# A change to a kernel

A Trainium2 kernel in raw Bass. Each change is traced through the code before it is run; then its result is given, and at the end why.

## The inputs

From the reference program:

~~~python
D_MODEL = 1024
BATCH = 1
SEQ = 256
DEPTH = 2
CTX_LEN = 256
GRID_W = 64
N_BRANCH = 4
BRANCH_W = D_MODEL // 2
RET_HEADS = 4
RET_DH = BRANCH_W // RET_HEADS
RET_CHUNK = 128
SC_KERNEL = 3
CF_KERNEL = 31
ATT_HEADS = 8
ATT_KV_HEADS = 2
ATT_DH = BRANCH_W // ATT_HEADS
ATT_KV_W = ATT_KV_HEADS * ATT_DH
ATT_BLOCK = 128
WINDOW = 128
ROPE_BASE = 10000.0
ROPE_AXIS_FREQS = ATT_DH // 4
EPS = 1e-6
NEG_INF = -1e30
IN_NAMES = ('ret_q', 'ret_k', 'ret_v', 'ret_z',
            'sc_b', 'sc_c', 'sc_x', 'sc_z',
            'cf_glu', 'cf_z',
            'att_q', 'att_k', 'att_v', 'att_z',
            'merge_gates')
IN_SIZES = (BRANCH_W, BRANCH_W, BRANCH_W, BRANCH_W,
            BRANCH_W, BRANCH_W, BRANCH_W, BRANCH_W,
            2 * BRANCH_W, BRANCH_W,
            BRANCH_W, ATT_KV_W, ATT_KV_W, BRANCH_W,
            N_BRANCH * D_MODEL)
IN_TOTAL = sum(IN_SIZES)
N_MIXERS = 2
N_A = (DEPTH + 1) // 2
N_B = DEPTH // 2
D_RNN = D_MODEL
RG_BLOCKS = 4
def setup_inputs(seed=0):
    out = dict(first_inputs(seed))
    for name, value in second_inputs(seed + 1).items():
        if name != "x":
            out[name + "_2"] = value
    return out
def setup_inputs(seed=0):
    import zlib
    import numpy as np
    out = dict(_drawn_inputs(seed))
    spreads = {}
    factors = {'cf_conv_b': 6.894,
     'cf_ln_b': 8.0,
     'att_sink': 8.0,
     'ffn_conv_b_2': 7.082,
     'rg_conv_b_2': 4.303,
     'rg_ba_2': 48.635,
     'rg_bx_2': 22.341,
     'gla_b_alpha_2': 8.0}
    for name, (base, spread) in spreads.items():
        noise = np.random.default_rng([zlib.crc32(name.encode()), seed]).standard_normal(out[name].shape)
        drawn = base * np.exp(spread * noise) if base else spread * noise
        out[name] = jnp.asarray(drawn.astype(out[name].dtype))
    for name, factor in factors.items():
        out[name] = (out[name] * factor).astype(out[name].dtype)
    return out
~~~

## The kernel

This version passes the check below. Parts that the changes do not touch are left out, as marked.

~~~python
from contextlib import ExitStack
import numpy as np
import concourse.bass as bass
from concourse import mybir
F32 = mybir.dt.float32
F32R = mybir.dt.float32r
ACT = mybir.ActivationFunctionType
ALU = mybir.AluOpType
AX_X = mybir.AxisListType.X
P = 128
D = 1024
KT = D // P
S = 256
ST = S // P
BW = 512
BT = BW // P
# ... lines 17 to 20 left out
SC_K, CF_K, FF_K, RG_K = 3, 31, 3, 4
# ... lines 22 to 33 left out
PLAIN = 2
AHEAD = 3
GROUP = 3
BEHIND = 3
SLAB = 2048
BANKS = 8
LATE_N = S + 2
OFF = 48
LATE_IN = 8
ADDED = 6
IN_STAGE, IN_MODS, IN_AT = "in", (4, 4, 4, 3, 3, 3, 3), (4, 5, 6, 7, 7, 8, 9)
EARLY_GATES = 4
IN_COL = dict(ret_q=0, ret_k=512, ret_v=1024, ret_z=1536, sc_b=2048, sc_c=2560, sc_x=3072, sc_z=3584,
              cf_a=4096, cf_g=4608, cf_z=5120, att_q=5632, att_kv=6144, att_z=6400, gates=6912)
BRANCHES = dict(ret=0, sc=1, cf=2, att=3)
MERGE_ORDER = ("sc", "ret", "att", "cf")
PARAMS = dict(norm_w=2 * 8, gn_w=2 * 4, sc_w=2 * 4 * SC_K, cf_w=2 * 4 * CF_K, cf_b=2 * 4, ln_w=2 * 4, ln_b=2 * 4,
              sink=2 * 8, b_mod=2 * 24, fin_w=8, decay=16, lam=8, c_vec=24,
              ada_b=2 * 48, norm_g=2 * 4 * 8, ff_w=2 * FF_K * 44, ff_b=2 * 44,
# ... lines 53 to 59 stand in the diff
LATE = len(LEVELS) * HALF
def offsets(sizes):
    at, out = 0, {}
    for name, n in sizes.items():
        out[name] = (at, n)
        at += n
    return out, at
PARAM_AT, N_PARAM = offsets(PARAMS)
TABLE_AT, N_TABLE = offsets(TABLES)
class Steps:
    def __init__(self, sem, known):
        self.sem, self.known, self.n, self.now = sem, known, 0, {}
    def does(self, *names):
        self.n += 1
        for name in names:
            assert name not in self.now, name
            self.now[name] = self.n
        return self.sem, 1
    def did(self, name):
        if name in self.now:
            return self.sem, self.now[name]
        return self.sem, (self.known[name] if self.known is not None else 1)
def program(nc, io, counts):
    ctx = ExitStack()
    with ctx:
        def sbuf(name, cols, dtype=F32):
            return ctx.enter_context(nc.sbuf_tensor(name, [P, cols], dtype))
        def sem(name):
            return ctx.enter_context(nc.semaphore(name))
        counts = counts or dict(tensor=None, vector=None, scalar=None)
        tensor = Steps(sem("tensor_done"), counts["tensor"])
        vector = Steps(sem("vector_done"), counts["vector"])
        scalar = Steps(sem("scalar_done"), counts["scalar"])
        def emptied(name):
# ... lines 94 to 96 left out
            return vector.sem, 1
        def used(slab):
            for e in (vector, tensor):
                if "used " + slab in (e.known or {}):
                    return e.did("used " + slab)
            return vector.sem, 1
# ... lines 103 to 111 stand in the diff
        xT = sbuf("xT", KT * 2 * S)[:].rearrange("p (t s) -> p t s", t=KT)
        h_parts = [sbuf(n, KT * (2 * S + 16), F32R)[:].rearrange("p (t s) -> p t s", t=KT) for n in ("h_hi", "h_lo")]
        h_flat = [h.rearrange("p t s -> p (t s)") for h in h_parts]
        def tiles_of(h, cols):
            return h[:, OFF:OFF + KT * cols].rearrange("p (t s) -> p t s", t=KT)
# ... lines 117 to 120 left out
        both_hi, both_lo = (h.rearrange("p t s -> p (t s)")[:, 0:KT * 2 * S].rearrange("p (t s) -> p t s", t=KT)
# ... lines 122 to 127 left out
        def param(name, *dims):
            at, n = PARAM_AT[name]
            ap = params[:, at:at + n]
            if len(dims) == 1:
                return ap.rearrange("p (a b) -> p a b", a=dims[0])
            if len(dims) == 2:
                return ap.rearrange("p (a b c) -> p a b c", a=dims[0], b=dims[1])
            if len(dims) == 3:
                return ap.rearrange("p (a b c d) -> p a b c d", a=dims[0], b=dims[1], c=dims[2])
            return ap
        def table(name):
            at, n = TABLE_AT[name]
            return tables[:, at:at + n]
        ident, ones, turn = table("ident"), table("ones"), table("turn")
# ... lines 142 to 145 left out
        c_rows = shapes.rearrange("p (v n) -> p v n", v=2)
        at = TABLE_AT["ahead"][0]
# ... lines 148 to 150 left out
        with nc.sbuf_tensor("arena", [P, arena_cols], F32) as arena:
            pass
        arena_r = sbuf("arena_r", arena_cols, F32R)
        def carve(at, *dims):
# ... lines 155 to 178 left out
        branch = dict(ret=ret_o, sc=s_br, cf=f_br, att=att_o)
        def merged_part(l, lo, k):
            if l:
                at = (0, 6400)[k // 4] + OFF + 2 * S * (k % 4) + S * lo
                return arena_r[:, at:at + S]
            if k < 6:
                at = (0, 2304, 6400)[k // 2] + 4 * S * (k % 2) + 2 * S * lo
# ... lines 186 to 196 left out
        def branch_part(l, lo, b, t):
            if l:
                at = 16704 + OFF + 2 * S * t + S * lo
# ... lines 200 to 204 left out
            return att_o[:, n, S:2 * S]
        def gate_at(l, m):
# ... lines 207 to 215 stand in the diff
        lv = carve(0, 8, GLA_H * S)
        gla_o = carve(4096, ST, D)
        gq, gk, la, le, gg = (carve(8192 + 1024 * i, GLA_H, S) for i in range(5))
        lprod, lsum = carve(10240, len(LEVELS), HALF), carve(10240 + LATE, HALF)
        r_sil = carve(11264, ST, D)
# ... lines 221 to 241 left out
        c2_row = sbuf("c2_row", D)[:]
# ... lines 243 to 246 left out
        csil = small[:, 32:56].rearrange("p (t v) -> p t v", t=KT)
# ... lines 248 to 256 left out
        mod1 = [mods[:, 48 * l:48 * l + 48].rearrange("p (n v) -> p n v", v=2) for l in range(2)]
# ... lines 258 to 310 left out
        def bank(name):
            return psum[bank_at[name] % BANKS]
        stream, w_units, unit_of = [], [], {}
        def by_rows(w):
            return w.rearrange("(t p) n -> p t n", p=P)
        def cols(name, w, c0, n=256):
# ... lines 317 to 339 left out
            split_cols(f"w {name} {l}.{i}", tiles, io["w_in"][l], IN_COL[name] + 256 * i, run)
# ... lines 341 to 442 left out
        def side_tiles(l):
# ... lines 444 to 446 left out
            first, mid = (2, (1, 3)) if l == 0 else (2 * BT, (1,))
            rest = names[first + len(mid):]
            steps = (1 + (l == 0)) * 2 * BT + 1
            in_step = [rest[len(rest) * i // steps:len(rest) * (i + 1) // steps] for i in range(steps)]
# ... lines 451 to 460 stand in the diff
            return ring[n % RING][:, 0:a * b].rearrange("p (a b) -> p a b", a=a)
        def landed(n):
            return slab_landed[n % RING], 16 * (n // RING + 1)
        block = ctx.enter_context(nc.Block())
        @block.tensor
        def _(pe):
            state_ = dict(bank=0, layer=0)
            def take(name):
                n = slab_of[name]
                pe.wait_ge(*landed(n))
                return slot_of(n)
            def open_bank(name):
                n = state_["bank"]
                state_["bank"] += 1
                bank_at[name] = n
                if n >= BANKS:
                    pe.wait_ge(*emptied(order[n - BANKS]))
                order.append(name)
                return psum[n % BANKS]
            order = []
            def keep_clock(n):
                b = state_["bank"]
                if b >= BANKS:
                    pe.wait_ge(*emptied(order[b - BANKS]))
                for _ in range(n):
                    pe.matmul(psum[b % BANKS][:, 0:S], ones, tables[:, 0:S], start=True, stop=True)
            def tile(name, w, c0, rhs, n, free=None):
                out = open_bank(name)
                nk = w.shape[1]
                for k in range(nk):
                    m = pe.matmul(out[:, 0:n], w[:, k, c0:c0 + P], rhs(k), start=k == 0, stop=k == nk - 1)
                m.then_inc(*tensor.does("filled " + name, *([f"used {free}"] if free else [])))
            def unit(name):
                u = unit_of[name]
                pe.wait_ge(*scalar.did(f"hi {u}"))
                pe.wait_ge(*vector.did(f"lo {u}"))
                return w_hi[u % PARTS], w_lo[u % PARTS], f"used unit {u}"
            def tokens(views):
                return lambda k, n: views[state_["layer"]][:, k, 0:n]
            def three_products(out, ws, k, hi, lo, start, stop):
                pe.matmul(out, ws[0][:, k, :], hi, start=start, stop=False)
                pe.matmul(out, ws[0][:, k, :], lo, start=False, stop=False)
                return pe.matmul(out, ws[1][:, k, :], hi, start=False, stop=stop)
            def both_parts(name):
                def ready(k):
                    pe.wait_ge(*scalar.did(f"hi {name}.{k}"))
                    pe.wait_ge(*vector.did(f"lo {name}.{k}"))
                return ready
# ... lines 509 to 528 left out
            def project_group(names, n, ready, hi=tokens(in_hi), lo=tokens(in_lo), before=None, behind=0):
                opened = {}
                def products(name, k):
                    if name not in opened:
                        opened[name] = unit(name), open_bank(name)
                    w, out = opened[name]
                    m = three_products(out[:, 0:n], w, k, hi(k, n), lo(k, n), k == 0, k == KT - 1)
                    if k == KT - 1:
                        m.then_inc(*tensor.does("filled " + name, w[2]))
                first, third = (names[:-1], names[-1:]) if behind else (names, [])
# ... lines 539 to 546 left out
                for k in range(KT - behind, KT):
                    for name in third:
                        products(name, k)
            def turn_tokens(name, src, tiles):
                pe.wait_ge(*scalar.did("rows " + name))
                out = open_bank("turned " + name)
# ... lines 553 to 571 stand in the diff
                    pe.wait_ge(*scalar.did(f"sq {name}.{k}"))
                    m = pe.matmul(out[:, 0:n], ones_pp, squares(name, k, n), start=k == 0, stop=k == tiles - 1)
                    m.then_inc(*tensor.does(f"summed {name}.{k}", *(["filled " + name] if k == tiles - 1 else [])))
            def added_sums(name, n):
                out = open_bank(name)
# ... lines 577 to 584 left out
            pe.wait_ge(*scalar.did("csil"))
            for l in range(2):
# ... lines 587 to 589 left out
                if l == 0:
                    pe.wait_ge(early_landed, 16)
# ... lines 592 to 617 stand in the diff
                else:
                    def last_sum(k):
                        if k == KT // 2:
                            added_sums("n1 1", 2 * S)
                    late = (lambda k, n: x1_hi[:, k, :]), (lambda k, n: x1_lo[:, k, :])
                    pe.wait_ge(*scalar.did("shift hi n1 1"))
                    pe.wait_ge(*vector.did("shift lo n1 1"))
# ... lines 625 to 643 left out
                first, in_ret, in_step = side_tiles(l)
# ... lines 645 to 678 left out
                def ret_out(hd, g):
# ... lines 680 to 686 left out
                    for t in range(ST):
                        rows = out[:, P * t:P * t + P]
# ... lines 689 to 825 left out
                def products(c, k, t):
                    if c == len(slabs):
                        slabs.append(take(f"w rgo {c}"))
                        outs.append([open_bank(f"rows {tag}.{c}.{i}") for i in range(ST)])
                    m = pe.matmul(outs[c][t][:, 0:2 * P], xc[:, k, P * t:P * t + P], slabs[c][:, k, :],
                                  start=k == 0, stop=k == KT - 1)
                    if k == KT - 1:
                        m.then_inc(*tensor.does(f"filled rows {tag}.{c}.{t}", *([f"used w rgo {c}"] if t == ST - 1 else [])))
# ... lines 834 to 889 left out
            pe.wait_ge(*vector.did("shift lo n2 0"))
# ... lines 891 to 929 left out
            pe.wait_ge(late_landed, 32)
# ... lines 931 to 962 left out
            for n in range(GLA_H * ST):
# ... lines 964 to 970 left out
                for q in range(len(LEVELS)):
                    for h in range(2):
                        c = slice(sl.start + HALF * h, sl.start + HALF * h + HALF)
                        rows = slice(HALF * h, HALF * h + HALF)
# ... lines 975 to 1014 left out
            rows_out("gla", 0, [units[0:2], units[2:4]], y_part, both_parts("gla"), later_heads)
            rows_out("gla", 1, [row_units("y gla.1.", BLOCK_SLABS)], y_part)
            gain_rows("ffn 1")
            ffn(1)
        @block.sync
# ... lines 1020 to 1053 stand in the diff
                    sp.wait_ge(*scalar.did(f"q_dec 1.{HEADS - 1}"))
                    sp.dma_start(level, io["level"]).then_inc(late_landed, 16)
                    sp.dma_start(gla_a, io["gla_w_alpha_2"][0]).then_inc(late_landed, 16)
                if name == "w rga":
# ... lines 1058 to 1072 stand in the diff
                    sp.wait_ge(*scalar.did(f"q_dec 0.{HEADS - 1}"))
                    sp.dma_start(shapes, io["c_rows"][:, 0:2 * D]).then_inc(c_rows_landed, 16)
                if name == "w sc_c 1.0":
                    sp.wait_ge(*vector.did("mod 1.23"))
# ... lines 1077 to 1083 stand in the diff
                                                          else name.startswith("w branch"))))
                due += [(n, IN_STAGE, i, None) for i, at in enumerate(IN_AT) if at == n]
                if name.startswith("w out 0"):
# ... lines 1087 to 1089 left out
            for t in range(ST):
                for h in range(2):
                    sp.wait_ge(*vector.did(f"out row {t}.{h}"))
                    sp.dma_start(io["out"][P * t:P * t + P, 512 * h:512 * h + 512], y_rows(t)[:, 2 * h:2 * h + 2, :])\
                        .then_inc(out_landed, 16)
            sp.wait_ge(out_landed, 16 * 2 * ST)
        @block.scalar
        def _(act):
            def evacuate(name, dst, func=ACT.Copy, also=(), last=True, **kw):
                act.wait_ge(*tensor.did("filled " + name))
                names = list(also) + ([f"emptied {name}"] if last else [])
                src = bank(name)[0:dst.shape[0], 0:int(np.prod(dst.shape[1:]))]
                if len(dst.shape) == 3:
                    src = src.rearrange("p (a b) -> p a b", a=dst.shape[1])
                return nc.scalar.activation(dst, src, func, **kw)\
                    .then_inc(*scalar.does(*names))
            fed = dict(n=0)
            def split_to(last):
                while fed["n"] <= last:
                    u = fed["n"]
                    act.wait_ge(*landed(w_units[u][0]))
                    if u >= PARTS:
                        act.wait_ge(*tensor.did(f"used unit {u - PARTS}"))
                    src, hi, _ = unit_parts(u)
                    nc.scalar.activation(hi, src, ACT.Copy)\
                        .then_inc(*scalar.does(f"hi {u}"))
                    fed["n"] += 1
            def first_units(tile):
                split_to(unit_of[tile] + PARTS - 1)
            def late_parts(name, src, ready, gain, hi, k):
                act.wait_ge(*ready)
                nc.scalar.activation(hi[:, k, 2:LATE_N], src, ACT.Identity, scale=gain).then_inc(*scalar.does(f"hi {name}.{k}"))
            def shift_high(name, hi, shift):
                nc.scalar.activation(hi[:, :, 0:2], shift.unsqueeze(2).broadcast_to([P, KT, 2]), ACT.Copy)\
                    .then_inc(*scalar.does(f"shift hi {name}"))
            def square_tile(name, n, k, src, ready, read, **kw):
                act.wait_ge(*ready)
# ... lines 1127 to 1129 left out
            def late_evacuate(name, dst, func=ACT.Identity, also=()):
                act.wait_ge(*vector.did("scaled " + name))
                out = bank(name)
                nc.scalar.activation(dst, out[:, 2:LATE_N], func, bias=late_bias(name))\
                    .then_inc(*scalar.does(*also, f"emptied {name}"))
# ... lines 1135 to 1137 left out
            def square_all(name, n, tiles, src, ready=None, also=None):
                for k in range(tiles):
                    if ready:
                        act.wait_ge(*ready(k))
                    if k >= 4:
                        act.wait_ge(*tensor.did(f"summed {name}.{k - 4}"))
                    nc.scalar.activation(act_t[k % 4][:, 0:n], src(k), ACT.Square)\
                        .then_inc(*scalar.does(f"sq {name}.{k}"))
                    if also:
                        also(k)
            warmed = dict(n=0)
            def warm_sqrt(name):
                i = warmed["n"]
                nc.scalar.activation(warm[:, i:i + 1], eps, ACT.Sqrt).then_inc(*scalar.does(f"warm {name}"))
# ... lines 1152 to 1166 stand in the diff
                        before(k)
                    act.wait_ge(*vector.did(f"normed {name}.{k}"))
                    for g in groups:
                        a = nc.scalar.activation(hi[:, k, S * g:S * g + S], dve_t[k % 4][:, S * g:S * g + S],
# ... lines 1171 to 1183 stand in the diff
                    a = nc.scalar.activation(c_rows[:, v, :], c_rows[:, v, :], ACT.Silu)
# ... lines 1185 to 1216 stand in the diff
                def first_out(kind, n, late):
                    name = f"{kind} {l}.{n}"
                    freed, to, func, late_func = ("cx", 0, ACT.Copy, ACT.Identity) if kind == "sc_c" \
# ... lines 1220 to 1228 left out
                def normed_high(part, g, k):
                    act.wait_ge(*vector.did(f"normed {part}.{k}"))
                    nc.scalar.activation(h_hi[:, k, S * g:S * g + S], normed_at(g, k), ACT.Identity,
                                         bias=mod1[1][:, k, g:g + 1]).then_inc(*scalar.does(f"hi {part}.{k}"))
# ... lines 1233 to 1272 left out
                first, in_ret, in_step = side_tiles(l)
# ... lines 1274 to 1292 left out
                for n, (hd, g) in enumerate(units):
                    if n in in_ret:
                        side_out(in_ret[n])
                    if g == 0:
                        if hd >= 2:
                            act.wait_ge(*vector.did(f"q_wt {l}.{hd - 2}"))
                        for d in range(2):
                            a = nc.scalar.activation(act_t[hd % 2][:, S * d:S * d + S],
                                                     table("q_pos")[:, S * d:S * d + S], ACT.Exp,
                                                     scale=log_g[:, l, d, hd:hd + 1])
# ... lines 1303 to 1316 left out
                for i in range(len(att) + 1):
                    if i < len(att):
# ... lines 1319 to 1322 left out
                        for s in range(2):
# ... lines 1324 to 1326 left out
                            nc.scalar.activation(exps[o + s][:, 0:n], bank(name)[:, 0:n], ACT.Exp, scale=ATT_SCALE,
                                                 bias=soft_m[:, o + s:o + s + 1], accum_out=soft_s[:, o + s:o + s + 1])\
                                .then_inc(*scalar.does(f"att_e {l}.{i}.{s}", "emptied " + name))
# ... lines 1330 to 1339 left out
                def high_parts(b):
                    for t in range(BT):
                        act.wait_ge(*vector.did(f"branch {l}.{b}.{t}"))
# ... lines 1343 to 1665 left out
            def turned_high(n):
                act.wait_ge(*tensor.did(f"filled gla turned {n}"))
                nc.scalar.activation(y_hi[:, n, :], bank(f"gla turned {n}")[:, 0:S], ACT.Identity,
                                     scale=param("gla_g")[:, n % 2:n % 2 + 1]).then_inc(*scalar.does(f"hi gla.{n}"))
# ... lines 1670 to 1690 left out
            nc.scalar.activation(head_dev, head_sums, ACT.Sqrt, scale=1.0 / (2 * P), bias=eps).then_inc(*scalar.does("head dev"))
# ... lines 1692 to 1707 left out
        def _(dve):
            def step(ins, *names):
                ins.then_inc(*vector.does(*names))
            def after(name):
                dve.wait_ge(*vector.did(name))
            def filled(name):
                dve.wait_ge(*tensor.did("filled " + name))
            def settled():
                dve.wait_ge(vector.sem, vector.n)
# ... lines 1717 to 1721 left out
            def normed(name, groups, gain, shift, hi=h_hi, lo=h_lo):
                def tile(k):
                    if k >= 4:
                        after(f"lo {name}.{k - 4}")
                    for g in groups:
                        sl = slice(S * g, S * g + S)
                        ins = nc.vector.scalar_tensor_tensor(dve_t[k % 4][:, sl], xT[:, k, sl], gain(k, g),
                                                             stat2[:, sl], ALU.mult, ALU.mult)
                        step(ins, *([f"normed {name}.{k}"] if g == groups[-1] else []))
                def low(i):
                    dve.wait_ge(*scalar.did(f"hi {name}.{i}"))
                    after(f"normed {name}.{i}")
                    for g in groups:
                        sl = slice(S * g, S * g + S)
                        ins = nc.vector.scalar_tensor_tensor(lo[:, i, sl], dve_t[i % 4][:, sl], shift(i, g),
                                                             hi[:, i, sl].bitcast(F32), ALU.add, ALU.subtract)
                        step(ins, *([f"lo {name}.{i}"] if g == groups[-1] else []))
# ... lines 1739 to 1743 left out
            def shift_low(name, hi, lo, shift):
                dve.wait_ge(*scalar.did(f"shift hi {name}"))
# ... lines 1746 to 1755 left out
            def split_to(last):
                while fed["n"] <= last:
                    u = fed["n"]
                    dve.wait_ge(*scalar.did(f"hi {u}"))
                    if u >= PARTS:
                        dve.wait_ge(*tensor.did(f"used unit {u - PARTS}"))
                    src, hi, lo = unit_parts(u)
                    step(nc.vector.tensor_tensor(lo, src, hi.bitcast(F32), ALU.subtract),
                         f"lo {u}", *(["used " + stream[w_units[u][0]][0]] if w_units[u][3] else []))
                    fed["n"] += 1
# ... lines 1766 to 1769 left out
                split_to(split_until(tile))
            def first_units(tile):
# ... lines 1772 to 1779 stand in the diff
                if kind == "mod":
                    if scratch_written:
                        after(scratch_written[-1])
                    scratch_written.append(name + " c")
                    for v in range(2):
                        step(nc.vector.tensor_tensor_reduce(w if v else scratch, w, c_rows[:, v, :], 1.0,
                                                            param("b_mod", 2)[:, l, c:c + 1], ALU.mult, ALU.add,
                                                            mod1[l][:, c, v:v + 1]), name if v else name + " c")
                else:
                    step(nc.vector.tensor_tensor_reduce(w, w, c2_row, 1.0, param("ada_b", 2)[:, l, c:c + 1],
                                                        ALU.mult, ALU.add, mod2[l][:, c:c + 1]), name)
            def mod_blocks(blocks):
# ... lines 1792 to 1806 stand in the diff
                     f"gain1 {l}.{a}")
                after(f"gain1 {l}.{a}")
# ... lines 1809 to 1817 left out
            def decays():
                at = PARAM_AT["decay"][0]
# ... lines 1820 to 1852 left out
            for l in range(2):
                nx = 2 * S if l == 0 else S
                groups = (0, 1) if l == 0 else (0,)
# ... lines 1856 to 1898 stand in the diff
                    dve.wait_ge(shapes_landed, 32)
                def grouped(ap):
                    return ap.rearrange("p (g s) -> p g s", g=ng)
                def short_in(n, late):
# ... lines 1903 to 1908 left out
                    dve.wait_ge(*scalar.did(f"sc_c {l}.{n}"))
# ... lines 1910 to 1947 left out
                if l == 0:
                    settled()
                    dve.wait_ge(*scalar.did("c2 row"))
# ... lines 1951 to 1967 left out
                else:
                    split_for("sc_c 1.0")
                    dve.wait_ge(*scalar.did("dev n1 1"))
# ... lines 1971 to 2349 left out
                def low(k):
                    dve.wait_ge(*scalar.did(f"hi {name}.{k}"))
                    step(nc.vector.scalar_tensor_tensor(x_lo[:, k, :], pair_tile(k), shift[:, k:k + 1],
                                                        x_hi[:, k, :].bitcast(F32), ALU.add, ALU.subtract), f"lo {name}.{k}")
# ... lines 2354 to 2548 left out
            dve.wait_ge(late_landed, 32)
            for n in range(GLA_H * ST):
# ... lines 2551 to 2564 left out
                for h in range(2):
                    rows = slice(HALF * h, HALF * h + HALF)
# ... lines 2567 to 2614 left out
                row_totalled("gla", t)
            split_to(unit_of["y gla.1.3"])
# ... lines 2617 to 2623 stand in the diff
    out = {"ident": np.eye(P), "ones": np.ones((P, P)), "eps": np.full((P, 1), EPS), "eps2": np.full((P, 1), EPS * EPS)}
    turn = np.zeros((P, P))
# ... lines 2626 to 2632 left out
    row, col = (i // 64).astype(np.float32), (i % 64).astype(np.float32)
# ... lines 2634 to 2652 left out
def pack_params(a):
    def cols(v):
# ... lines 2655 to 2657 left out
    def rows(v):
        return np.broadcast_to(np.asarray(v).reshape(1, -1), (P, np.asarray(v).size))
    c_vec = np.stack([cols(a["c"][0]), cols(a["c_ctx"]), cols(a["c_2"][0])], 2).reshape(P, -1)
    wz = np.asarray(a["gla_w_in_2"])[0][:, 3072:3088].reshape(KT, P, 16).transpose(1, 0, 2).reshape(P, -1)
    parts = dict(norm_w=cols(a["norm_w"]), gn_w=cols(a["ret_gn_w"]), sc_w=cols(a["sc_conv_w"]), cf_w=cols(a["cf_conv_w"]),
                 cf_b=cols(a["cf_conv_b"]), ln_w=cols(a["cf_ln_w"]), ln_b=cols(a["cf_ln_b"]), sink=rows(a["att_sink"]),
                 b_mod=cols(a["b_mod"]), fin_w=cols(a["final_norm_w"]), decay=rows(a["ret_decay"]),
# ... lines 2665 to 2670 left out
    return np.ascontiguousarray(np.concatenate([parts[n] for n in PARAMS], 1))
def kernel(**inputs):
# ... lines 2673 to 2680 stand in the diff
    arrays["c_rows"] = np.ascontiguousarray(np.broadcast_to(c_rows, (P, 3 * D)))
    arrays["fin_row"] = np.ascontiguousarray(np.broadcast_to(np.asarray(inputs["final_norm_w"]), (P, D)))
    arrays["w_mod_t"] = np.ascontiguousarray(np.asarray(inputs["w_mod"]).transpose(0, 2, 1))
    arrays["ada_w_t"] = np.ascontiguousarray(np.asarray(inputs["ada_w_2"]).transpose(0, 2, 1))
    def build(counts):
        nc = _bacc.Bacc("TRN2", target_bir_lowering=False, num_devices=1, dynamic_dma_scratch_size=4096)
        io = {n: nc.dram_tensor(f"in_{n}", a.shape, F32, kind="ExternalInput").ap() for n, a in arrays.items()}
        io["out"] = nc.dram_tensor("out", (S, D), F32, kind="ExternalOutput").ap()
# ... lines 2689 to 2694 left out
~~~

## The check

Each version is built for the chip and then run in the instruction-level simulator with its race detector on. The run must end, and the outputs must be finite and agree with the reference within bounds. A version can fail by a data race, a semaphore race, a deadlock, NaN or inf, wrong values, a read of memory that it has not written, or a refusal by the build. The simulator fills memory that was never written with NaN and refuses most reads of bytes that still belong to an earlier tile.

## Change 1, to the kernel above

~~~diff
--- before.py
+++ after.py
@@ -53,7 +53,9 @@
               rg_w=RG_K * 8, rg_b=8, rg_ba=8, rg_bx=8, gla_b=4, gla_g=2, gla_z=8 * 16)
 TABLES = dict(ident=P, ones=P, k_pos=4, eps=1, eps2=1, turn=P, band=2 * P, cos=S, sin=S, ahead=2 * S, behind=2 * S, q_pos=2 * S)
 EARLY = 2 * P + 6
-START = 4
+PAIRS = 4
+QUARTER = 32
+FIRST_SLABS = (("sc_c", 0), ("sc_x", 0), ("sc_c", 256))
 MOD_SLOTS = 4
 MOD_LATER = 2
 HALF = P // 2
@@ -103,9 +105,9 @@
         slab_landed = [sem(f"slab_landed{i}") for i in range(RING)]
         mod_landed = [sem(f"mod_landed{i}") for i in range(MOD_SLOTS)]
         params_landed, early_landed, tables_landed = sem("params_landed"), sem("early_landed"), sem("tables_landed")
-        start_landed = [sem(f"start_landed{i}") for i in range(2 * START)]
+        start_landed = [sem(f"start_landed{i}") for i in range(2 * PAIRS)]
         c_rows_landed, shapes_landed = sem("c_rows_landed"), sem("shapes_landed")
-        x_landed, late_landed, out_landed = sem("x_landed"), sem("late_landed"), sem("out_landed")
+        x_landed, late_landed, out_landed = [sem(f"x_landed{i}") for i in range(2)], sem("late_landed"), sem("out_landed")
         fin_landed = sem("fin_landed")
         ring = [sbuf(f"ring{i}", SLAB) for i in range(RING)]
         params, tables = sbuf("params", N_PARAM), sbuf("tables", N_TABLE)
@@ -207,9 +209,9 @@
             return early_gate(m) if l and m < EARLY_GATES else act_t[m % 4][:, 0:2 * S if l == 0 else S]
         x1_hi, x1_lo = (arena_r[:, c:c + KT * LATE_N].rearrange("p (t s) -> p t s", t=KT)
                         for c in (8448, 8448 + KT * LATE_N))
-        def row_of(i):
-            return arena[:, 17408 + 2 * P * i:17408 + 2 * P * i + 2 * P]
-        start_scratch = carve(16384, D)
+        c_cols, pick = carve(16384, KT, QUARTER), carve(18688, 2)
+        def mod_row(p):
+            return arena[:, 16640 + 4 * P * p:16640 + 4 * P * p + 4 * P]
         yT = carve(0, KT, S)
         xb_pad = carve(4096, KT, S + RG_K - 1)
         xc, gel, rr, tt_, ix, a2 = (carve(6168 + 2048 * i, KT, S) for i in range(6))
@@ -451,10 +453,8 @@
             if l:
                 in_step = [rest[0:1], rest[1:4]] + [[name] for name in rest[4:]]
             return names[:first], dict(zip(mid, names[first:])), in_step
-        def start_slot(i):
-            return carve(SLAB * i, KT, 256)
-        def start_blocks(i):
-            return carve(SLAB * i, 2, D)
+        def start_slot(p):
+            return carve(4 * P * KT * p, KT, 4 * P)
         slab_of = {name: n for n, (name, _, _) in enumerate(stream)}
         def slot_of(n):
             a, b = stream[n][2]
@@ -553,19 +553,52 @@
                 for t in range(tiles):
                     m = pe.transpose(out[:, P * t:P * t + P], src[:, P * t:P * t + P], ident)
                 m.then_inc(*tensor.does("filled turned " + name))
-            def shift_rows(i):
-                pe.wait_ge(start_landed[i], 16)
-                w = start_slot(i)
-                out = open_bank(f"shift row {i}")
-                for k in range(KT):
-                    m = pe.matmul(out[0:2, 0:256], csil[:, k, 0:2], w[:, k, :], start=k == 0, stop=k == KT - 1)
-                m.then_inc(*tensor.does(f"filled shift row {i}"))
-            def shift_cols(i):
-                pe.wait_ge(*scalar.did(f"shift row {i}"))
-                out = open_bank(f"shift {i}")
-                for j in range(2):
-                    m = pe.transpose(out[:, 2 * j:2 * j + 2], row_of(i)[0:2, P * j:P * j + P], ident[0:2, 0:2])
-                m.then_inc(*tensor.does(f"filled shift {i}"))
+            def mod_rows(p):
+                out = open_bank(f"mod row {p}")
+                for h in range(2):
+                    pe.wait_ge(start_landed[2 * p + h], 16)
+                    for j in range(4):
+                        k = 4 * h + j
+                        m = pe.matmul(out[QUARTER * j:QUARTER * j + QUARTER, 0:4 * P], c_cols[:, k, :], start_slot(p)[:, k, :],
+                                      start=h == 0, stop=h == 1)
+                m.then_inc(*tensor.does(f"filled mod row {p}"))
+            def mod_cols(p):
+                pe.wait_ge(*scalar.did(f"mod row {p}"))
+                out = open_bank(f"mod cols {p}")
+                for j in range(4):
+                    m = pe.matmul(out[:, 2 * j:2 * j + 2], mod_row(p)[:, P * j:P * j + P], pick, start=True, stop=True)
+                m.then_inc(*tensor.does(f"filled mod cols {p}"))
+            def start_group(first, second, third, ready):
+                opened = {}
+                def products(name, k):
+                    if name not in opened:
+                        opened[name] = unit(name), open_bank(name)
+                    w, out = opened[name]
+                    m = three_products(out[:, 0:2 * S], w, k, both_hi[:, k, :], both_lo[:, k, :], k == 0, k == KT - 1)
+                    if k == KT - 1:
+                        m.then_inc(*tensor.does("filled " + name, w[2]))
+                def two_units(k):
+                    ready(k)
+                    products(first, k)
+                    products(second, k)
+                for k in range(4):
+                    two_units(k)
+                mod_rows(2)
+                products(third, 0)
+                products(third, 1)
+                mod_cols(2)
+                products(third, 2)
+                products(third, 3)
+                mod_rows(3)
+                two_units(4)
+                mod_cols(3)
+                two_units(5)
+                products(third, 4)
+                products(third, 5)
+                two_units(6)
+                two_units(7)
+                products(third, 6)
+                products(third, 7)
             def sum_all(name, n, tiles):
                 out = open_bank(name)
                 for k in range(tiles):
@@ -592,26 +625,23 @@
                     def c_row(i):
                         out = open_bank(f"c row {i}")
                         for j in range(4):
-                            m = pe.matmul(out[:, P * j:P * j + P], csil[:, 4 * (i % 2) + j, i // 2:i // 2 + 1].broadcast_to([P, P]),
+                            m = pe.matmul(out[:, P * j:P * j + P], csil[:, 4 * i + j, 2:3].broadcast_to([P, P]),
                                           ident, start=True, stop=True)
                         m.then_inc(*tensor.does(f"filled c row {i}"))
-                    for i in range(4):
+                    for i in range(2):
                         c_row(i)
                     sum_all("n1 0", 2 * S, KT)
-                    for i in range(4, 6):
-                        c_row(i)
-                    shift_rows(0)
-                    shift_cols(0)
-                    shift_rows(1)
-                    shift_cols(1)
-                def later_shifts(k):
-                    if k in (2, 4):
-                        shift_rows(1 + k // 2)
-                    if k in (3, 5):
-                        shift_cols(1 + k // 2)
+                    pe.wait_ge(*scalar.did("c cols"))
+                    pe.wait_ge(*vector.did("pick"))
+                    mod_rows(0)
+                    mod_cols(0)
+                    keep_clock(6)
+                    mod_rows(1)
+                    keep_clock(2)
+                    mod_cols(1)
                 todo = first_tiles(l)
                 if l == 0:
-                    project_group(todo[:GROUP], nx, both_parts("n1 0"), before=later_shifts)
+                    start_group(*todo[:GROUP], both_parts("n1 0"))
                     pe.wait_ge(tables_landed, 16)
                     for name in todo[GROUP:]:
                         project(name, nx)
@@ -1020,34 +1050,30 @@
         def _(sp):
             sp.dma_start(params[:], io["params"]).then_inc(params_landed, 16)
             sp.dma_start(tables[:, 0:EARLY], io["tables"][:, 0:EARLY]).then_inc(early_landed, 16)
-            def start_scales(i):
-                w = io["w_mod_t"][0][D + 256 * i:D + 256 * i + 256, :].rearrange("(j p) k -> p j k", p=P)
-                sp.dma_start(start_blocks(START + i), w).then_inc(start_landed[START + i], 16)
-            def start_shifts(i):
-                sp.dma_start(start_slot(i), by_rows(io["w_mod"][0])[:, :, 256 * i:256 * i + 256])\
-                    .then_inc(start_landed[i], 16)
+            def start_slabs(p):
+                for h in range(2):
+                    at = 2 * P * KT * (2 * p + h)
+                    sp.dma_start(arena[:, at:at + 2 * P * KT], io["w_start"][2 * p + h]).then_inc(start_landed[2 * p + h], 16)
             def mod_block(m, free):
                 kind, l, c = m
-                sp.wait_ge(*vector.did(free))
+                sp.wait_ge(*free)
                 sp.dma_start(mod_slot(m), io["w_mod_t" if kind == "mod" else "ada_w_t"][l][P * c:P * c + P, :])\
                     .then_inc(mod_in(m)[0], 16)
             def mod_blocks(l, pair, half):
-                free = f"start mod {2 * START - 1}" if l == IN_STAGE else f"branch {l}.cf.{BT - 1}"
+                free = tensor.did(f"filled mod cols {PAIRS - 1}") if l == IN_STAGE else vector.did(f"branch {l}.cf.{BT - 1}")
                 blocks = mod_plan.get((l, pair), ())
                 half_at = len(blocks) // 2
                 for m in blocks if half is None else blocks[half_at:] if half else blocks[:half_at]:
                     n = mod_slot_of[m]
                     before = mod_order[n - MOD_SLOTS] if n >= MOD_SLOTS else None
                     if before is not None and before in sum((mod_plan.get((l, i), []) for i in range(pairs + KT)), []):
-                        mod_block(m, "%s %d.%d" % before)
+                        mod_block(m, vector.did("%s %d.%d" % before))
                     else:
                         mod_block(m, free)
             due = []
-            sp.dma_start(xT[:, :, 0:S], by_rows(io["x"])).then_inc(x_landed, 16)
-            sp.dma_start(xT[:, :, S:2 * S], by_rows(io["ctx"])).then_inc(x_landed, 16)
-            start_scales(0)
-            start_scales(1)
-            start_shifts(0)
+            for h in range(2):
+                sp.dma_start(xT[:, 4 * h:4 * h + 4, :], io["x_ctx"][:, 4 * h:4 * h + 4, :]).then_inc(x_landed[h], 16)
+            start_slabs(0)
             for n, (name, src, _) in enumerate(stream):
                 if name == "w rgo 0":
                     sp.wait_ge(*vector.did(f"expo 1.{HEADS - 1}"))
@@ -1058,15 +1084,13 @@
                     sp.wait_ge(*tensor.did("filled out 1.0"))
                     sp.dma_start(fin_row, io["fin_row"]).then_inc(fin_landed, 16)
                 if n == 1:
-                    start_shifts(1)
+                    start_slabs(1)
                 if n == 2:
-                    for i in (2, 3):
-                        start_scales(i)
-                        start_shifts(i)
+                    start_slabs(2)
+                    start_slabs(3)
                 if n == 3:
                     sp.dma_start(tables[:, EARLY:shapes_at], io["tables"][:, EARLY:shapes_at]).then_inc(tables_landed, 16)
                 if n == 4:
-                    sp.wait_ge(*vector.did(f"start mod {2 * START - 1}"))
                     sp.dma_start(shapes, io["tables"][:, shapes_at:]).then_inc(shapes_landed, 16)
                 if name == "w cf_z 0.0":
                     sp.wait_ge(*vector.did(f"expo 0.{HEADS - 1}"))
@@ -1077,7 +1101,10 @@
                     sp.dma_start(shapes, io["tables"][:, shapes_at:]).then_inc(shapes_landed, 16)
                 if n >= RING:
                     sp.wait_ge(*used(stream[n - RING][0]))
-                sp.dma_start(slot_of(n), src).then_inc(landed(n)[0], 16)
+                if n < len(FIRST_SLABS):
+                    sp.dma_start(ring[n][:, 0:KT * 2 * P], io["w_first"][n]).then_inc(landed(n)[0], 16)
+                else:
+                    sp.dma_start(slot_of(n), src).then_inc(landed(n)[0], 16)
                 if name.startswith(("w gate", "w branch")) and not name.startswith(f"w gate 1.{MERGE_ORDER[0]}"):
                     l, b, i = name.split(" ")[2].split(".")
                     due.append((n + MOD_LATER, int(l), KT // 2 * MERGE_ORDER.index(b) + int(i), (None if name.startswith(f"w branch 1.{MERGE_ORDER[0]}")
@@ -1152,15 +1179,8 @@
                 warmed["n"] += 1
             def deviation(name, n, count):
                 evacuate(name, stat[:, 0:n], ACT.Sqrt, [f"dev {name}"], scale=1.0 / count, bias=eps)
-            def shift_row(i):
-                evacuate(f"shift row {i}", row_of(i)[0:2, :], also=[f"shift row {i}"])
-            def shift_col(i):
-                name = f"shift {i}"
-                act.wait_ge(*tensor.did("filled " + name))
-                for j in range(2):
-                    a = nc.scalar.activation(mod1[0][:, 2 * i + j, :], bank(name)[:, 2 * j:2 * j + 2], ACT.Identity,
-                                             bias=param("b_mod", 2)[:, 0, 2 * i + j:2 * i + j + 1])
-                a.then_inc(*scalar.does("emptied " + name, f"shift col {i}"))
+            def mod_row_out(p):
+                evacuate(f"mod row {p}", mod_row(p), also=[f"mod row {p}"])
             def modulated(name, groups, shift, before=None, hi=h_hi):
                 for k in range(KT):
                     if before:
@@ -1171,13 +1191,14 @@
                                                  ACT.Identity, bias=shift(k, g))
                     a.then_inc(*scalar.does(f"hi {name}.{k}"))
             def start_shift(k):
-                if k == 3:
+                if k == 2:
+                    split_to(2)
+                if k == 4:
+                    mod_row_out(2)
+                if k == 6:
                     split_to(3)
-                if k in (4, 6):
-                    shift_row(k // 2)
-                    shift_col(k // 2)
-                if k % 2 == 0:
-                    act.wait_ge(*scalar.did(f"shift col {k // 2}"))
+                    mod_row_out(3)
+                act.wait_ge(*vector.did(f"start shift {k // 2}"))
             def silu_rows(n):
                 act.wait_ge(c_rows_landed, 16 * (n - 1))
                 for v in range(2):
@@ -1185,32 +1206,26 @@
                 a.then_inc(*scalar.does(f"c rows {n}"))
             act.wait_ge(params_landed, 16)
             nc.scalar.activation(small[:, 32:56], param("c_vec"), ACT.Silu).then_inc(*scalar.does("csil"))
+            act.wait_ge(*vector.did("c cols z"))
+            nc.scalar.activation(c_cols[:, :, 0:2], param("c_vec", KT)[:, :, 0:2], ACT.Silu).then_inc(*scalar.does("c cols"))
             at = PARAM_AT["decay"][0]
             nc.scalar.activation(lp[0], params[:, at:at + 24], ACT.Abs).then_inc(*scalar.does("lp abs"))
             act.wait_ge(*scalar.did("lp abs"))
             nc.scalar.activation(lp[1], lp[0], ACT.Exp, scale=-1.0).then_inc(*scalar.does("lp exp"))
             def c_row(i):
-                row = c2_row if i >= 4 else c_rows[:, i // 2, :]
-                evacuate(f"c row {i}", row[:, 512 * (i % 2):512 * (i % 2) + 512],
-                         also=["c rows 1"] if i == 3 else ["c2 row"] if i == 5 else [])
-            for i in range(4):
+                evacuate(f"c row {i}", c2_row[:, 512 * i:512 * i + 512], also=["c2 row"] if i else [])
+            for i in range(2):
                 c_row(i)
             for l in range(2):
                 nx = 2 * S if l == 0 else S
                 groups = (0, 1) if l == 0 else (0,)
                 if l == 0:
                     act.wait_ge(early_landed, 16)
-                    act.wait_ge(x_landed, 32)
-                    square_all("n1 0", 2 * S, KT, lambda k: xT[:, k, :])
+                    square_all("n1 0", 2 * S, KT, lambda k: xT[:, k, :], lambda k: (x_landed[k // 4], 16))
                     deviation("n1 0", 2 * S, D)
-                    for i in range(4, 6):
-                        c_row(i)
+                    mod_row_out(0)
                     split_to(1)
-                    shift_row(0)
-                    shift_col(0)
-                    split_to(2)
-                    shift_row(1)
-                    shift_col(1)
+                    mod_row_out(1)
                     modulated("n1 0", (0, 1), lambda k, g: mod1[0][:, k, g:g + 1], start_shift, both_hi)
                 if l:
                     act.wait_ge(shapes_landed, 32)
@@ -1772,8 +1787,10 @@
                 split_to(unit_of[tile] + PARTS - 1)
             def bcast(ap, n):
                 return ap.unsqueeze(2).broadcast_to([ap.shape[0], ap.shape[1], n])
+            step(nc.vector.memset(c_cols, 0.0), "c cols z")
             dve.wait_ge(params_landed, 16)
             dve.wait_ge(early_landed, 16)
+            step(nc.vector.tensor_reduce(pick, ident.rearrange("p (j r) -> p r j", r=QUARTER)[:, 0:2, :], AX_X, ALU.add), "pick")
             scratch_written = []
             def modulate_block(kind, l, c, w, scratch):
                 name = f"{kind} {l}.{c}"
@@ -1792,15 +1809,16 @@
                 for m in blocks:
                     dve.wait_ge(*mod_in(m))
                     modulate_block(*m, mod_slot(m), stats)
-            def start_block_done(i, j):
-                if j == 0:
-                    dve.wait_ge(start_landed[i], 16)
-                modulate_block("mod", 0, 2 * i + j, start_blocks(i)[:, j, :], start_scratch)
-                if j:
-                    vector.now[f"start mod {i}"] = vector.n
-            def start_blocks_done(i):
-                start_block_done(i, 0)
-                start_block_done(i, 1)
+            def start_modulation(p):
+                name = f"mod cols {p}"
+                filled(name)
+                out = bank(name)[:, 0:8].rearrange("p (q n v) -> p q n v", q=2, n=2)
+                for q in range(2):
+                    c = KT * q + 2 * p
+                    step(nc.vector.tensor_tensor(mod1[0][:, c:c + 2, :], out[:, q], bcast(param("b_mod", 2)[:, 0, c:c + 2], 2),
+                                                 ALU.add), *([f"start scale {p}", "emptied " + name] if q else [f"start shift {p}"]))
+                after(f"start scale {p}")
+                modulation1(0, 2 * p, 2 * p + 2)
             def modulation1(l, a, b):
                 step(nc.vector.scalar_tensor_tensor(gain1[l][:, a:b, :], mod1[l][:, 8 + a:8 + b, :], 1.0,
                                                     bcast(param("norm_w", 2)[:, l, a:b], 2), ALU.add, ALU.mult),
@@ -1856,43 +1874,36 @@
                 ng = len(groups)
                 settled()
                 if l == 0:
-                    dve.wait_ge(early_landed, 16)
-                    dve.wait_ge(*scalar.did("csil"))
                     decays()
-                    dve.wait_ge(*scalar.did("c rows 1"))
-                    start_blocks_done(START)
-                    start_blocks_done(START + 1)
-                    dve.wait_ge(x_landed, 32)
+                    for landed_half in x_landed:
+                        dve.wait_ge(landed_half, 16)
                     inverse("n1 0", 2 * S)
                     tile, low = normed("n1 0", (0, 1), lambda k, g: gain1[0][:, k, g:g + 1], lambda k, g: mod1[0][:, k, g:g + 1],
                                       both_hi, both_lo)
-                    after(f"start mod {START + 1}")
-                    modulation1(0, 0, 4)
-                    split_to(1)
+                    start_modulation(0)
                     tile(0)
                     tile(1)
-                    split_to(2)
+                    split_to(0)
                     low(0)
+                    split_to(1)
                     low(1)
+                    start_modulation(1)
                     tile(2)
                     tile(3)
-                    split_to(3)
                     low(2)
                     low(3)
-                    for k in (4, 6):
-                        if k == 4:
-                            start_blocks_done(START + 2)
-                        else:
-                            start_block_done(START + 3, 0)
-                            low(4)
-                            low(5)
-                            start_block_done(START + 3, 1)
-                        after(f"start mod {START + k // 2}")
-                        modulation1(0, k, k + 2)
-                        tile(k)
-                        tile(k + 1)
-                    low(KT - 2)
-                    low(KT - 1)
+                    split_to(2)
+                    start_modulation(2)
+                    tile(4)
+                    tile(5)
+                    low(4)
+                    low(5)
+                    split_to(3)
+                    start_modulation(3)
+                    tile(6)
+                    tile(7)
+                    low(6)
+                    low(7)
                 step(nc.vector.memset(cx[l][:, :, 0:ng, 0:1], 0.0), f"cx z0 {l}")
                 step(nc.vector.memset(cx[l][:, :, 0:ng, S + 1:S + 2], 0.0), f"cx z1 {l}")
                 if l:
@@ -2617,7 +2628,7 @@
             boundary("gla", "n3 1", 1, 2, "ffg 1.0")
             ffn(1)
     return dict(tensor=tensor.now, vector=vector.now, scalar=scalar.now)
-WEIGHTS = ("w_mod", "w_in", "w_branch", "w_out", "ffn_w_up_2", "ffn_w_down_2", "rg_w_in_2", "rg_wa_2",
+WEIGHTS = ("w_in", "w_branch", "w_out", "ffn_w_up_2", "ffn_w_down_2", "rg_w_in_2", "rg_wa_2",
            "rg_wx_2", "rg_w_out_2", "gla_w_in_2", "gla_w_out_2", "gla_w_alpha_2")
 def shape_tables():
     p, i = np.arange(P), np.arange(S)
@@ -2673,8 +2684,13 @@
     import concourse.bacc as _bacc
     from concourse.bass_utils import run_bass_kernel_spmd as _run
     arrays = {n: np.ascontiguousarray(np.asarray(inputs[n])) for n in WEIGHTS}
-    arrays["x"] = np.ascontiguousarray(np.asarray(inputs["x"])[0].T)
-    arrays["ctx"] = np.ascontiguousarray(np.asarray(inputs["ctx"])[0].T)
+    x_ctx = np.concatenate([np.asarray(inputs["x"])[0].T, np.asarray(inputs["ctx"])[0].T], 1)
+    arrays["x_ctx"] = np.ascontiguousarray(x_ctx.reshape(KT, P, 2 * S).transpose(1, 0, 2))
+    w_mod = np.asarray(inputs["w_mod"])[0].reshape(2, 4, P, 3, PAIRS, 2 * P)
+    arrays["w_start"] = np.ascontiguousarray(w_mod[:, :, :, 0:2].transpose(4, 0, 2, 1, 3, 5).reshape(2 * PAIRS, P, -1))
+    w_in = np.asarray(inputs["w_in"])[0].reshape(KT, P, -1)
+    first = [w_in[:, :, IN_COL[name] + c:IN_COL[name] + c + 2 * P].transpose(1, 0, 2) for name, c in FIRST_SLABS]
+    arrays["w_first"] = np.ascontiguousarray(np.stack(first).reshape(len(FIRST_SLABS), P, -1))
     arrays["params"] = pack_params(inputs)
     arrays["tables"], arrays["level"] = shape_tables()
     c_rows = np.concatenate([np.asarray(inputs["c"])[0], np.asarray(inputs["c_ctx"]), np.asarray(inputs["c_2"])[0]])
~~~

### Trace

1. Hunks in order.
- Constants: `START` becomes `PAIRS`, plus `QUARTER` and `FIRST_SLABS`.
- Semaphores: `x_landed` becomes a list of two. `start_landed` stays at eight.
- Arena: `c_cols`, `pick` and `mod_row` replace `row_of` and `start_scratch`. `start_slot(p)` is now [P, 8, 512].
- PE: `mod_rows`, `mod_cols` and `start_group` replace `shift_rows` and `shift_cols`. Only two `c_row` calls remain, and `keep_clock` is added.
- SP: `start_slabs`, the IN_STAGE `free`, x_ctx in halves, no wait before the n == 4 shapes DMA, and `w_first` for slabs 0 to 2.
- ACT: `mod_row_out`, `start_shift`, `c cols`.
- DVE: memset, `pick`, `start_modulation`, and a new start order.
- Host: `x_ctx`, `w_start`, `w_first`. `w_mod`, `x` and `ctx` are dropped.

2. Arena ranges. `start_slot(p)` is 4096p to 4096p+4096, ending at 16384. `c_cols` is 16384 to 16640. `mod_row(p)` is 16640+512p, with the last ending at 18688. `pick` is 18688 to 18690. These are disjoint. The arena already reaches 16704+48+2048 = 18800 through `branch_part`, so nothing runs past the end.

3. Host layout of `w_start`. Rows split as (h, j, p) and columns as (3, pair, 256). `[:, :, :, 0:2]` keeps shift and scale, and the transpose gives (pair, h, p, j, q, 256). That is 4*2*256 = 2048 columns per half. The DMA writes at 2048*(2p+h), so k = 4h+j sits at slot column 512k, laid out as q*256 + c. This agrees with `start_slot(p)[:, k, :]`. `x_ctx` is (P, KT, 2S) with x first, as `xT` had it. `w_first` is P by (KT, 256), the layout of a 2048-column slab. Whether stream slabs 0 to 2 are sc_c 0, sc_x 0, sc_c 256 rests on lines left out.

4. `mod_rows`. The output is at partitions 32j, with a 32-column stationary operand and a 512-column moving operand, one full bank. Does `start=h == 0` in quadrant 1 clear quadrant 0's partial sums? The Trainium skill's PSUM page puts the zero region at bank times the quadrants written, so the four groups are independent. Each quadrant gets k = j with start, then k = 4+j added. Its TensorE page admits output starts 0/32/64/96. All 128 rows of the bank are written, because `c_cols` is 32 wide and zero-filled beyond columns 0:2. The full `evacuate` therefore reads written data.

5. `pick`. `ident` viewed as "p (j r) -> p r j", cut to r = 0:2 and summed over j, gives 1 where p % 32 == v. `mod_cols` then sums the four partials of c_v for 128 columns into out[:, 2j:2j+2]. In `start_modulation`, column 2j+v is read as (q, n, v) with j = 2q+n, and the mod row's columns are q*256 + n*128. q = 0 lands at c = 2p (shift) and q = 1 at 8+2p (scale), each with its own b_mod. The [P,2,2] shapes match. The values are right.

6. First writers. `c_cols` is memset by DVE ("c cols z"), ACT waits for that and writes columns 0:2 ("c cols"), and PE waits for "c cols" and "pick". `pick` reads ident after `dve.wait_ge(early_landed, 16)`. `param("c_vec", KT)` is [P, 8, 3], the same order as csil. Each matmul half waits on `start_landed[2 * p + h]`. All of these close.

7. Banks. PE opens c row 0, c row 1, n1 0, mod row 0, mod cols 0 (0 to 4), mod row 1 (5), mod cols 1 (6), first (7), second (8), mod row 2 (9), third (10), mod cols 2 (11), mod row 3 (12), mod cols 3 (13). `keep_clock` writes banks 5 and 6 before they are opened. No other engine touches those yet, and PE matmuls complete in order. Opens 8 to 13 wait for emptied c row 0, c row 1, n1 0, mod row 0, mod cols 0, mod row 1. Of these only mod cols 0 is a vector event. The body of `emptied` is left out, and its visible fallback is `vector.sem`.

8. Could the three engines wait in a circle?
- Start: ACT takes dev, mod row 0, split 0 and 1, then mod row 1. PE's mod row 1 needs only its DMA. DVE's `start_modulation(0)` needs mod cols 0, which PE issues after ACT's mod row 0. Tiles 0 and 1 follow, then ACT hi 0 and 1, then lows 0 and 1.
- Pair 1: mod cols 1 needs only mod row 1. Tiles 2 and 3 follow, with ACT doing `split_to(2)` first.
- Pair 2: ACT at k = 4 waits for filled mod row 2. PE reaches that after ready(3), which needs low 3; DVE issues low 3 before `split_to(2)` and `start_modulation(2)`. PE then needs the third unit. Taken as unit 2, its hi was made at ACT k = 2 and its lo just before `start_modulation(2)`. PE issues mod cols 2 and DVE goes on.
- Pair 3: PE issues mod row 3 before `two_units(4)`. hi 4, hi 5, low 4 and low 5 depend only on pair 2. ACT at k = 6 makes hi 3 and then mod row 3; DVE's `split_to(3)` needs only hi 3. mod cols 3 follows `two_units(4)`, and `start_modulation(3)` releases ACT.

There is no circle. If the third tile were unit 3, PE would wait for a lo that DVE makes only after mod cols 2. `first_tiles` is left out. The units go round a ring of `PARTS` in use order, and slab 0 holds two 128-column tiles, which makes the third tile unit 2.

9. Is PARTS at least 4? The old ACT code ran `split_to(3)` at k = 3, before any unit could be used up, so units 0 to 3 need no "used unit" wait.

10. DVE data dependencies. `tile(0)` reads gain1 and stat2. `modulation1` issues its step after `inverse` and waits for it, and that count covers earlier DVE steps. `after(f"start scale {p}")` also covers the shift write that `low` reads. ACT waits for `start shift {k // 2}` before reading mod1. dve_t reuse: tile(4) waits for lo 0 and tile(7) for lo 3, all issued earlier.

11. Removed waits. csil on DVE: `decays` uses lp, which ACT writes after csil, so that wait never covered lp and the covering wait must lie in the omitted body. "c rows 1": `c_row` no longer writes c_rows, and the start no longer reads it. The n == 4 shapes DMA therefore meets no earlier reader or writer of that region; `keep_clock` reads columns 0:256, inside EARLY. The wait for "c2 row" before its use remains.

12. Arena reuse. IN_STAGE blocks wait for filled mod cols 3. PE completes in order, so every start_slot, c_cols, pick and mod_row read is done by then. The memset, pick and ACT writes precede those reads. DVE's cx memsets follow `filled("mod cols 3")` inside `start_modulation(3)`. ACT's first tile writes follow a fill later than mod cols 3. All are ordered.

13. Semaphores. Each start and x semaphore carries one DMA and is waited at 16, which is the full count. `square_all`'s ready lambda returns the pair (semaphore, 16). Names: gain1 0.0, 0.2, 0.4 and 0.6 are unique, and `start shift` and `start scale` differ per p. Omitted uses of `x_landed`, io["x"] or "c rows 1" cannot be seen.

14. Weighing. No fault was met. The riskiest new access is the four-quadrant accumulation in one bank, closed by the per-quadrant zero region together with `start=h == 0`. Next is the PE/ACT/DVE interleave, closed by DVE's `split_to(2)` standing before `start_modulation(2)`. The rest of the risk lies in unprinted lines. The forecast is a pass.

Verdict before the run: it passes the check (chance of passing: 86 in 100).

### Result

The version passed the check. It also gave the right result on a Trainium2 chip.

## Why change 1 passed

A near version failed with a semaphore race:

~~~text
SemaphoreRace: Activation (I-12899) waits for semaphore $123 x_landed >= 16, which can be met by SP (I-12151) (incremented it to 16) and also by SP (I-12152) (incremented it to 32): on hardware the wait may pass after either.
~~~

From that version to this one:

~~~diff
--- before.py
+++ after.py
@@ -108,5 +108,5 @@
         start_landed = [sem(f"start_landed{i}") for i in range(2 * PAIRS)]
         c_rows_landed, shapes_landed = sem("c_rows_landed"), sem("shapes_landed")
-        x_landed, late_landed, out_landed = sem("x_landed"), sem("late_landed"), sem("out_landed")
+        x_landed, late_landed, out_landed = [sem(f"x_landed{i}") for i in range(2)], sem("late_landed"), sem("out_landed")
         fin_landed = sem("fin_landed")
         ring = [sbuf(f"ring{i}", SLAB) for i in range(RING)]
@@ -1073,5 +1073,5 @@
             due = []
             for h in range(2):
-                sp.dma_start(xT[:, 4 * h:4 * h + 4, :], io["x_ctx"][:, 4 * h:4 * h + 4, :]).then_inc(x_landed, 16)
+                sp.dma_start(xT[:, 4 * h:4 * h + 4, :], io["x_ctx"][:, 4 * h:4 * h + 4, :]).then_inc(x_landed[h], 16)
             start_slabs(0)
             for n, (name, src, _) in enumerate(stream):
@@ -1222,5 +1222,5 @@
                 if l == 0:
                     act.wait_ge(early_landed, 16)
-                    square_all("n1 0", 2 * S, KT, lambda k: xT[:, k, :], lambda k: (x_landed, 16 * (k // 4 + 1)))
+                    square_all("n1 0", 2 * S, KT, lambda k: xT[:, k, :], lambda k: (x_landed[k // 4], 16))
                     deviation("n1 0", 2 * S, D)
                     mod_row_out(0)
@@ -1876,5 +1876,6 @@
                 if l == 0:
                     decays()
-                    dve.wait_ge(x_landed, 32)
+                    for landed_half in x_landed:
+                        dve.wait_ge(landed_half, 16)
                     inverse("n1 0", 2 * S)
                     tile, low = normed("n1 0", (0, 1), lambda k, g: gain1[0][:, k, g:g + 1], lambda k, g: mod1[0][:, k, g:g + 1],
~~~

The near version let ACT start on the first half of `xT` after `(x_landed, 16 * (k // 4 + 1))`, while SP issued both half loads on that one semaphore with nothing between them. The message names this: Activation waits for `x_landed >= 16`, which SP can meet with the increment to 16 or with the one to 32.

The rule is in the message and in the Trainium skill's DMA page. Up to 16 engines finish independently, so increments from the second load can fill the count while the first half is incomplete. The advice there is one semaphore per in-flight slot. `dve.wait_ge(x_landed, 32)` was the full total of both loads, and the message does not blame it.

In the passing version `.then_inc(x_landed[h], 16)` gives each half its own semaphore. ACT waits on `(x_landed[k // 4], 16)`: tiles 0 to 3 on the first, 4 to 7 on the second. DVE waits for 16 on both. Each 16 is then the whole count of one load. The kernel before the change shared one semaphore safely because both engines waited only for 32.

The new weight halves follow the same rule: `start_landed[2 * p + h]` has eight semaphores for eight loads. The quadrant accumulation holds because each output covers its own 32 partitions, with `start=h == 0` per quadrant.

The trace in hindsight. The forecast was right. Step 13 closed the risk that the near version met: one load per x semaphore, each waited at its full 16. It did so in one line and did not rank it in step 14. The recount agrees: 18800 for the arena use through `branch_part`, 18690 as the end of `pick`, 2048 columns per half, banks 0 to 13 with opens 8 to 13 waiting on opens 0 to 5. Step 8 guessed that the third tile is unit 2, since `first_tiles` is left out; the pass shows that the interleave ends. Steps 3, 7, 10 and 11 rested partly on the left-out stream, `emptied`, `inverse` and `decays`. The chip result supports the quadrant reading of step 4.

To carry over. When a load is split into pieces so that a consumer can start on the first, check that each piece in flight has its own semaphore. A partial threshold on a shared one can be met by the later piece, while a wait for the full total is safe.
